# A change to a kernel

A Trainium2 kernel in raw Bass. Each change is traced through the code before it is run; then its result is given, and at the end why.

## The inputs

From the reference program:

~~~python
D_MODEL = 2048
BATCH = 1
SEQ = 256
DEPTH = 4
CHUNK = 64
Q_BLOCK = 128
N_MIXERS = 3
N_A = (DEPTH + 2) // 3
N_B = (DEPTH + 1) // 3
N_C = DEPTH // 3
PLE_DIM = 256
ROPE_THETA = 10000.0
EPS = 1e-6
DA_HEAD_DIM = 128
DA_V_DIM = 2 * DA_HEAD_DIM
DA_HEADS = D_MODEL // DA_V_DIM
DA_WIDTH = DA_HEADS * DA_V_DIM
MLA_NOPE = 128
MLA_ROPE = 64
MLA_V = 128
MLA_HEADS = D_MODEL // MLA_V
MLA_Q_RANK = 512
MLA_KV_RANK = 512
MLA_WIDTH = MLA_HEADS * MLA_V
LRU_WIDTH = D_MODEL
LRU_BLOCKS = 8
LRU_BLOCK = LRU_WIDTH // LRU_BLOCKS
CONV_WIDTH = 4
LRU_C = 8.0
F32 = jnp.float32
DEPTH_2 = 2
N_A_LAYERS = DEPTH_2 // 2
N_B_LAYERS = DEPTH_2 - N_A_LAYERS
SSD_EXPAND = 2
SSD_D_INNER = SSD_EXPAND * D_MODEL
SSD_HEAD_DIM = 64
SSD_N_HEADS = SSD_D_INNER // SSD_HEAD_DIM
SSD_N_GROUPS = 8
SSD_HEADS_PER_GROUP = SSD_N_HEADS // SSD_N_GROUPS
SSD_D_STATE = 128
SSD_CONV_W = 4
SSD_CHUNK = 256
SSD_BC_DIM = SSD_N_GROUPS * SSD_D_STATE
SSD_CONV_DIM = SSD_D_INNER + 2 * SSD_BC_DIM
def setup_inputs(seed=0):
    out = dict(first_inputs(seed))
    for name, value in second_inputs(seed + 1).items():
        if name != "x":
            out[name + "_2"] = value
    return out
def setup_inputs(seed=0):
    import zlib
    import numpy as np
    out = dict(_drawn_inputs(seed))
    spreads = {}
    factors = {'a_lambda_k1': 5.25,
     'a_lambda_q2': 3.025,
     'b_cq_norm': 8.0,
     'b_ckv_norm': 8.0,
     'b_q_nope_norm': 8.0,
     'b_q_rope_norm': 8.0,
     'b_k_nope_norm': 8.0,
     'b_k_rope_norm': 8.0,
     'c_b_a': 41.33,
     'c_b_x': 8.0,
     'ple_norm': 3.669,
     'ada_b_2': 8.0,
     'ln_g_2': 3.936,
     'ln_b_2': 4.018,
     'a_conv_b_2': 8.0,
     'a_D_2': 64.0,
     'a_norm_g_2': 26.151}
    for name, (base, spread) in spreads.items():
        noise = np.random.default_rng([zlib.crc32(name.encode()), seed]).standard_normal(out[name].shape)
        drawn = base * np.exp(spread * noise) if base else spread * noise
        out[name] = __import__('jax').numpy.asarray(drawn.astype(out[name].dtype))
    for name, factor in factors.items():
        out[name] = (out[name] * factor).astype(out[name].dtype)
    return out
~~~

## The kernel

This version passes the check below. Parts that the changes do not touch are left out, as marked.

~~~python
from contextlib import ExitStack, contextmanager
import math
import numpy as np
import concourse.bass as bass
from concourse import mybir
F32 = mybir.dt.float32
F32R = mybir.dt.float32r
I32 = mybir.dt.int32
ALU = mybir.AluOpType
ACT = mybir.ActivationFunctionType
AX = mybir.AxisListType
MUL, ADD, SUB, MAX, MIN = ALU.mult, ALU.add, ALU.subtract, ALU.max, ALU.min
P = 128
SEQ = 256
# ... lines 15 to 20 left out
A_HEADS = 8
B_PAIRS = 8
# ... lines 23 to 42 left out
CONST_PARTS = [("avg_model", P), ("avg_512", P), ("avg_256", P), ("avg_128", P), ("avg_64", P),
               ("ones", P), ("ident", P), ("swap_128", P), ("swap_64", P), ("mask", 3 * P), ("causal", P), ("pick", 64),
# ... lines 45 to 58 left out
def _c_slot(kind, n):
    if kind == "in":
        return n if n < 12 else n + 1
    return 12 + 5 * n if kind == "group" else min(18 + 5 * (n // 4), 32) + n % 4
# ... lines 63 to 65 left out
def _main_slots():
    heads = lambda at: [at + 12 * n + m for n in range(A_HEADS) for m in (0, 2, 3, 5, 6, 8, 9, 11)]
    out = heads(0) + list(range(96, 139)) + [139 + m for m in range(1, 8 * B_PAIRS, 2)] + list(range(203, C_FIRST))
    out += [C_FIRST + _c_slot(*at) for at in C_ORDER] + list(range(C_FIRST + len(C_ORDER), 307))
    return out + heads(307) + list(range(403, 640))
def _ada_slots():
    return ([12 * n + m for n in range(A_HEADS) for m in (1, 4, 7, 10)] + [139 + m for m in range(0, 8 * B_PAIRS, 2)]
            + [307 + 12 * n + m for n in range(A_HEADS) for m in (1, 4, 7, 10)])
def _ada_begins():
    ple = lambda at: [at + 1 + n for n in range(0, DT, 2)] + [at + 17, at + 19, at + 26, at + 28]
    out = [8 * n + 1 for n in range(A_HEADS)] + ple(64)
    out += [107 + 4 * n + m for n in range(B_PAIRS) for m in (2, 3)] + ple(139) + ple(209)
    return out + [243 + 8 * n + 1 for n in range(A_HEADS)] + ple(307) + [454 + 10 * n + m for n in range(DIL_HEADS) for m in (0, 8)]
ADA_BEGINS = _ada_begins()
MAIN_AT, ADA_AT, LOADS = [], [], []
for _n, _at in enumerate(_main_slots()):
    MAIN_AT.append(len(LOADS))
    LOADS.append(("main", _n, _at))
# ... lines 84 to 89 stand in the diff
    def __init__(self, counts, who):
        self.k, self.i, self.per, self.bank = {}, None, {}, 0
        self.counts, self.who = counts, who
    def at(self, name, more=0):
        k = self.k.get(name, 0) + more
        n = self.per.get(name, 0)
        if self.i is None or n == 0:
            return max(k, 0)
        return self.i * n + k
    def next(self, name, n=1):
        self.k[name] = self.k.get(name, 0) + n
        return self.at(name)
    def fours(self, name, more):
        k = (self.k.get(name, 0) + more) // 4
# ... lines 104 to 106 left out
    def loop(self, eng, name, first, last):
        per = self.counts.get((self.who, name), {})
        start = dict(self.k)
        with eng.Fori(first, last) as i:
            self.i, self.per = i, per
            for n, v in per.items():
                self.k[n] = self.k.get(n, 0) - first * v
# ... lines 114 to 118 left out
        self.k = {n: start.get(n, 0) + (last - first) * seen.get(n, 0) for n in set(start) | set(seen)}
# ... lines 120 to 123 left out
def _program(nc, ctx, t, counts):
    def sb(name, shape, dt=F32):
        return ctx.enter_context(nc.sbuf_tensor(name, shape, dt))
    def sem(name):
        return ctx.enter_context(nc.semaphore(name))
# ... lines 129 to 137 left out
    cos_a, sin_a = sb("cos_a", [P, SEQ]), sb("sin_a", [P, SEQ])
# ... lines 139 to 156 left out
            v = v.rearrange("p (a b c) -> p a b c", a=shape[0], b=shape[1])
        return v
    G = [ctx.enter_context(nc.psum_tensor(f"g{n}", [P, 512], F32)) for n in range(2)]
    bN = ctx.enter_context(nc.psum_tensor("norm_bank", [P, 512], F32))
    bR = ctx.enter_context(nc.psum_tensor("rope_bank", [P, 512], F32))
    bT = ctx.enter_context(nc.psum_tensor("turn_bank", [P, 512], F32))
    bS = [ctx.enter_context(nc.psum_tensor(f"score_bank{n}", [P, 512], F32)) for n in range(2)]
    bO = ctx.enter_context(nc.psum_tensor("out_bank", [P, 512], F32))
    small_in = sem("small_in")
    h_in = sem("h_in")
    p_in = sem("p_in")
    landed = [sem(f"landed{n}") for n in range(RAW)]
    hi_ready, lo_ready = sem("hi_ready"), sem("lo_ready")
    half_used = sem("half_used")
# ... lines 171 to 179 stand in the diff
    weighted, mixed, mixed_read, y_ready = sem("weighted"), sem("mixed"), sem("mixed_read"), sem("y_ready")
    clamped, sig_ready = sem("clamped"), sem("sig_ready")
    trig_in, trig_out = sem("trig_in"), sem("trig_out")
    lam_in, lam_sum, lam_exp, lam_ready = sem("lam_in"), sem("lam_sum"), sem("lam_exp"), sem("lam_ready")
    p_ready, p_hi_ready, proj_done = sem("p_ready"), sem("p_hi_ready"), sem("proj_done")
    sq_head = sem("sq_head")
    dve_step, act_step = sem("dve_step"), sem("act_step")
    act_passed, pool_passed = sem("act_passed"), sem("pool_passed")
    soft_in, soft_out = sem("soft_in"), sem("soft_out")
    gates_in, gates_out, chain_in, chain_out = sem("gates_in"), sem("gates_out"), sem("chain_in"), sem("chain_out")
    gated, conv_done = sem("gated"), sem("conv_done")
    split_hi, split_lo = sem("split_hi"), sem("split_lo")
    group_done, group_read = sem("group_done"), sem("group_read")
    ada_in, ada_z = sem("ada_in"), sem("ada_z")
    ada_used, ada_done, mod_done = sem("ada_used"), sem("ada_done"), sem("mod_done")
    swap_in, dt_ready, conved = sem("swap_in"), sem("dt_ready"), sem("conved")
    masked, rows_done, rows_read, decayed = sem("masked"), sem("rows_done"), sem("rows_read"), sem("decayed")
    m_ready, yd_done, s_y_ready, s_sq = sem("m_ready"), sem("yd_done"), sem("s_y_ready"), sem("s_sq")
    s_sum, cb_done, cb_read, gluon = sem("s_sum"), sem("cb_done"), sem("cb_read"), sem("gluon")
    xdt_done, y_scaled = sem("xdt_done"), sem("y_scaled")
    pool_step, scaled_h = sem("pool_step"), sem("scaled_h")
    ln_done, ln_go, ln_sq, mod_x, mod_y = sem("ln_done"), sem("ln_go"), sem("ln_sq"), sem("mod_x"), sem("mod_y")
    d_in, scratch_free = sem("d_in"), sem("scratch_free")
    out_ready, stored = sem("out_ready"), sem("stored")
    def K(name, n=None, rows=P):
        a = CON[name]
        w = dict(CONST_PARTS)[name] if n is None else n
        return con[0:rows, a:a + w]
# ... lines 208 to 210 left out
    at = 0
    qs = view(at, 3, SEQ); at += 3 * SEQ
    sqh = view(at, 2, SEQ); at += 2 * SEQ
    qn = view(at, 2, SEQ); at += 2 * SEQ
    qr = view(at, 4, SEQ); at += 4 * SEQ
# ... lines 216 to 222 left out
    yo = view(at, 512); at += 512
# ... lines 224 to 226 left out
    proj_banks = [[bS[0], bS[1], bR, bT], [bO, bS[0], bS[1], bR]]
# ... lines 228 to 250 left out
    group_banks = (bR, bT, bO, bN)
# ... lines 252 to 262 left out
    s_ac, s_dt = cos_a, sin_a
    s_acm = [cos_b[0:64], cos_b[64:P]]
    s_bc = [sq[:, 0], sq[:, 1]]
    s_xv = [rstd[:], vec[:, 0:SEQ]]
    ln_c = view(0, DT, SEQ)
    d_q, d_k, d_v = view(0, 3, SEQ), view(3 * SEQ, 3, SEQ), view(6 * SEQ, 3, SEQ)
    d_vtok = view(9 * SEQ, 3, 2, P)
    d_s = view(12 * SEQ, 3, 384)
    d_mat = view(12 * SEQ + 1152, 3, 384)
    d_gz, d_zc = cos_a, sin_a
    ple_acc = [view((2 + n) * SEQ, SEQ) for n in range(2)]
    d_acc = [view((21 + n) * SEQ, SEQ) for n in range(2)]
    block = ctx.enter_context(nc.Block())
    @block.sync
    def _(sp):
        c = Steps(counts, "sp")
        sp.dma_start(vec[:], t["vecs"]).then_inc(small_in, 16)
# ... lines 280 to 288 stand in the diff
                    sp.wait_ge(ada_used, k + 1)
            sp.dma_start(raw[n % RAW][:], t["slots"][at]).then_inc(landed[n % RAW], 16)
        sp.wait_ge(out_ready, 1)
        sp.dma_start(t["out"], h[:]).then_inc(stored, 16)
        sp.wait_ge(stored, 16)
    @block.tensor
    def _(pe):
        c = Steps(counts, "pe")
        def slot():
            c.next("slot")
            pe.wait_ge(lo_ready, c.at("slot") * 2 + -1)
            return (c.k["slot"] - 1) % SPLIT
        def second_half():
            pe.wait_ge(lo_ready, c.at("slot") * 2)
# ... lines 303 to 319 left out
        def norm(mats, srcs, need, value):
            pe.wait_ge(factor_ready, c.at("norm"))
            pe.wait_ge(need, value)
            for n, s in enumerate(srcs):
                last = pe.matmul(bN[:, 0:SEQ], mats, s, start=n == 0, stop=n == len(srcs) - 1)
            last.then_inc(norm_summed, 1)
            c.next("norm")
        def norm_pair(mats, srcs):
# ... lines 328 to 331 left out
            last.then_inc(norm_summed, 1)
            c.next("norm")
        def model_norm():
            norm(K("avg_model"), [acc[:]], summed, c.next("sum", DT))
        def rotate(buf, swap, n=1):
            pe.wait_ge(rot_read, c.at("rot"))
            pe.wait_ge(scaled, c.next("scaled", n))
            pe.matmul(bR[:, 0:SEQ], swap, buf, start=True, stop=True).then_inc(rot_done, 1)
            c.next("rot")
        def turn(srcs, need, value):
            pe.wait_ge(turn_read, c.at("turn"))
            pe.wait_ge(need, value)
            for n, s in enumerate(srcs):
                last = pe.transpose(bT[:, n * P:(n + 1) * P], s, K("ident"))
# ... lines 346 to 350 left out
        def mod_columns(accs, fresh=False):
# ... lines 352 to 355 left out
            for e in range(2):
                last = pe.matmul(G[c.bank][:, SEQ + e:SEQ + e + 1], a[:, e * P:(e + 1) * P], K("ones", 1), start=True, stop=True)
# ... lines 358 to 397 left out
                if n in (5, 9, 13):
                    mod_columns(ple_acc)
            gates(*x)
        def a_turn_weights():
            turn([sm[:, 0, 0:P], sm[:, 0, P:2 * P], sm[:, 0, 2 * P:3 * P]], weighted, c.next("weighted"))
        def a_mix():
            pe.wait_ge(turn_read, c.at("turn"))
            pe.wait_ge(y_ready, c.at("mixed"))
            for e in range(2):
                o = bO[:, e * SEQ:(e + 1) * SEQ]
                pe.matmul(o, vtok[:, 0, e * P:(e + 1) * P], pt[:, 0:SEQ], start=True, stop=False)
                last = pe.matmul(o[:, P:SEQ], vtok[:, 1, e * P:(e + 1) * P], pt[:, SEQ:SEQ + P],
                                 start=False, stop=True)
            last.then_inc(mixed, 1)
# ... lines 412 to 421 stand in the diff
                square_tiles(hi, lo, arriving=DT if first and j == 0 else 0)
                if first and j == 0:
                    model_norm()
                if j in (1, 2, 3, 4):
                    norm(K("avg_128"), [sqh[:, (j - 1) % 2]], sq_head, c.next("sq_head"))
                if j == 1 and prev:
                    a_turn_weights()
                if j == 2 and prev:
# ... lines 430 to 440 stand in the diff
                        q, k = qr[:, s], qr[:, 2 + s]
                        pe.matmul(bS[s][:, 0:P], q[:, 0:P], k[:, 0:P], start=True, stop=True)
                        pe.matmul(bS[s][:, P:3 * P], q[:, P:SEQ], k, start=True, stop=True).then_inc(scored, 1)
                    c.next("score_read", 2)
                if j == 4 and odd:
                    mod_columns([acc[:]])
        def layer_a(x, y):
            hi, lo = x
            a_head(hi, lo, False, True, False)
            for n in range(1, A_HEADS):
                a_head(hi, lo, True, False, n % 2 == 1)
            pe.wait_ge(p_ready, c.next("p"))
            w = slot()
            pe.wait_ge(score_read, c.at("score_read"))
            pe.wait_ge(rot_read, c.at("rot"))
# ... lines 456 to 461 left out
            c.next("x", A_HEADS)
            out_and_gates(y, x)
        def b_pair(hi, lo, prev):
# ... lines 465 to 469 left out
            for n in range(4):
                tile(w, range(4 * n, 4 * n + 4), c_hi, c_lo, range(4, 8))
                if n == 1:
                    norm_pair(K("avg_128"), [bsq[:, 0], bsq[:, 1]])
            norm(K("avg_64"), [bsq[:, 2]], sq_head, c.next("sq_head"))
# ... lines 475 to 480 left out
            rotate(bq[:, 2], K("swap_64"), 3)
            norm_pair(K("avg_128"), [bsk[:, 0], bsk[:, 1]])
            turn([bv[:, s, n * P:(n + 1) * P] for s in range(2) for n in range(2)], tile_taken, c.at("tile", -1))
            square_tiles(hi, lo)
            pe.wait_ge(roped, c.next("roped"))
            pe.wait_ge(scaled, c.next("scaled", 2))
# ... lines 487 to 495 left out
        def b_turn_weights():
            turn([b_sm[:, 0, n * P:(n + 1) * P] for n in range(3)], weighted, c.next("weighted"))
            pe.wait_ge(rot_read, c.at("rot"))
            for n in range(3):
                last = pe.transpose(bR[:, n * P:(n + 1) * P], b_sm[:, 1, n * P:(n + 1) * P], K("ident"))
# ... lines 501 to 511 left out
        def layer_b(x, y):
            hi, lo = x
            for n in range(9):
# ... lines 515 to 517 left out
                if n in (4, 8):
                    c.next("sq_head", 4)
                    norm(K("avg_512"), [b_csq[:, n - 4 + m] for m in range(4)], sq_head, c.k["sq_head"])
            norm(K("avg_64"), [bsq[:, 0]], sq_head, c.next("sq_head"))
            rotate(b_cs[:, 0], K("swap_64"))
            c.next("roped")
            pe.wait_ge(x_lo, c.next("x", 8))
            b_pair(hi, lo, False)
            for _ in range(1, B_PAIRS - 1):
# ... lines 527 to 538 left out
            c.next("x", B_PAIRS)
# ... lines 540 to 559 left out
        def layer_c(x, y):
            for s, (kind, n) in enumerate(C_ORDER):
                if kind == "group":
# ... lines 563 to 572 left out
        def s_rows(m):
            pe.wait_ge(masked, c.next("rows"))
            pe.wait_ge(rows_read, c.at("rows", -1))
            ones = K("ones")
            pe.matmul(bR[:, 0:SEQ], ones[0:64], s_acm[0], start=True, stop=True)
# ... lines 578 to 588 left out
        def s_norm():
            norm(K("avg_512"), [acc[:]], s_sum, c.next("s_sum", 4))
        def s_turn_steps():
            turn([s_dt[:, 0:P], s_dt[:, P:SEQ], s_ac[:, 0:P], s_ac[:, P:SEQ]], dt_ready, 1)
        def s_group(prev, first=False):
            for n in range(10):
                j = n - 2
                square_tiles(p_hi, p_lo)
                if first and n == 3:
# ... lines 598 to 614 left out
        def s_project():
            pe.wait_ge(x_lo, c.next("x", 2))
            for _ in range(8):
# ... lines 618 to 620 left out
        def layer_norm():
            pe.wait_ge(tile_taken, c.at("tile"))
            for n in range(DT):
                last = pe.matmul(bR[:, 0:SEQ], K("avg_model"), h[:, n], start=n == 0, stop=n == DT - 1)
            last.then_inc(ln_done, 1)
            pe.wait_ge(factor_ready, c.at("norm"))
            for n in range(DT):
                pe.wait_ge(ln_sq, c.next("ln"))
                last = pe.matmul(bN[:, 0:SEQ], K("avg_model"), ln_c[:, n], start=n == 0, stop=n == DT - 1)
            last.then_inc(norm_summed, 1)
            c.next("norm")
        def layer_s():
            square_tiles(p_hi, p_lo, arriving=DT)
            s_group(False, first=True)
            s_group(True)
            for _ in range(1, S_PAIRS):
# ... lines 637 to 647 left out
        def d_scores(g):
            pe.wait_ge(tile_taken, c.at("tile", -1))
            pe.wait_ge(score_read, c.at("score_read"))
            b = (bS[0], bS[1], bR)[g]
# ... lines 652 to 669 left out
        def d_head(prev, first=False):
            for n in range(10):
                if first and n == 3:
                    pe.wait_ge(x_lo, c.next("x", DT))
                square_tiles(*((p_hi, p_lo) if 3 <= n <= 8 else (q_hi, q_lo)), arriving=DT if first and n == 0 else 0)
# ... lines 675 to 688 left out
        def layer_d():
            d_head(False, first=True)
            for _ in range(1, DIL_HEADS):
# ... lines 692 to 698 left out
            for _ in range(0, 2):
                for _ in range(4):
# ... lines 701 to 705 left out
        pe.matmul(bS[0][:, 0:4], K("ones"), tiny[:, 0:4], start=True, stop=True).then_inc(lam_sum, 1)
# ... lines 707 to 718 left out
    def _(act):
        c = Steps(counts, "act")
        def link(ins):
            ins.then_inc(act_step, 1)
            act.wait_ge(act_step, c.next("act"))
        def hold(sem_, value):
            act.wait_ge(sem_, value)
# ... lines 726 to 732 left out
        def factor_pair():
            act.wait_ge(factor_ready, c.at("norm"))
            act.wait_ge(norm_summed, c.next("norm"))
            link(act.activation(bN[:], bN[:], ACT.Ln, bias=K("eps_6")))
# ... lines 737 to 748 left out
        def tail(n, hi, gain, sem_, value, par):
            hold(sem_, value)
            act.activation(hi[:, n], h[:, n], ACT.Copy, scale=gain).then_inc(x_hi, 1)
            hold(summed, c.at("sum", -1))
            act.activation(sq[:, par], h[:, n], ACT.Square).then_inc(squared, 1)
            c.next("sum")
        def factor(dst, eps="eps_6"):
            act.wait_ge(factor_ready, c.at("norm"))
            act.wait_ge(norm_summed, c.next("norm"))
            link(act.activation(bN[:, SEQ:], bN[:, 0:SEQ], ACT.Ln, bias=K(eps)))
            act.activation(dst, bN[:, SEQ:], ACT.Exp, scale=-0.5).then_inc(factor_ready, 1)
        def factor_out():
            act.wait_ge(factor_ready, c.at("norm"))
            act.wait_ge(norm_summed, c.next("norm"))
            link(act.activation(bT[:, SEQ:], bT[:, 0:SEQ], ACT.Ln, bias=K("eps_6")))
            act.activation(rsn[:, 2], bT[:, SEQ:], ACT.Exp, scale=-0.5).then_inc(factor_ready, 1)
        def sigmoid(buf, sem_, value):
            act.wait_ge(sem_, value)
# ... lines 767 to 812 left out
        def a_square_out():
            act.wait_ge(mixed, c.next("mixed"))
            act.activation(yo, bO[:], ACT.Square).then_inc(mixed_read, 1)
        def a_y_hi(y, i):
            hold(y_ready, c.next("y"))
            act.activation(y[0][:, bass.ds(i * 2, 2), :], yo.rearrange("p (a b) -> p a b", a=2), ACT.Copy).then_inc(x_hi, 1)
# ... lines 819 to 826 left out
        def a_head(y, i, prev, first):
            for j in range(8):
# ... lines 829 to 831 left out
                if first and j == 0:
# ... lines 833 to 835 left out
                if j == 1 and prev:
                    turned(pt, bT[:, 0:384])
# ... lines 838 to 843 left out
                if j in (5, 6):
                    turned(vtok[:, :, (j - 5) * P:(j - 4) * P], bT[:, 0:SEQ].rearrange("p (a b) -> p a b", a=2))
# ... lines 846 to 849 left out
        def layer_a(layer, x, y):
# ... lines 851 to 853 left out
            for i in range(1, A_HEADS):
                a_head(y, i, True, False)
            turned(pt, bT[:, 0:384])
# ... lines 857 to 859 left out
            a_y_hi(y, A_HEADS - 1)
# ... lines 861 to 866 left out
        def b_turned():
            turned(b_sm[:, 0], bT[:, 0:384])
            turned(b_sm[:, 1], bR[:, 0:384])
        def b_pair(y, i, prev, p_of=None):
# ... lines 871 to 887 left out
            turned(b_vtok.rearrange("p a b c -> p (a b c)"), bT[:])
# ... lines 889 to 902 left out
        def layer_b(layer, x, y):
# ... lines 904 to 919 left out
            for i in range(1, B_PAIRS - 1):
                b_pair(y, i, True)
            b_pair(y, B_PAIRS - 1, True, layer)
            b_turned()
            p_slot()
            b_y_hi(y, B_PAIRS - 1)
            c.next("mixed", B_PAIRS)
# ... lines 927 to 956 left out
        def layer_c(layer, x, y):
# ... lines 958 to 962 left out
            for s, (kind, n) in enumerate(C_ORDER):
# ... lines 964 to 969 left out
                if kind == "group":
# ... lines 971 to 983 left out
                if kind == "z":
# ... lines 985 to 995 left out
        def modulated(hi, at, norm=False):
# ... lines 997 to 1020 left out
        def s_group(par, prev, first=False):
            for n in range(10):
                tick()
                if first and n == 0:
                    s_softplus_end()
                if first and 2 <= n <= 5:
# ... lines 1027 to 1038 left out
        def s_project():
            for _ in range(8):
# ... lines 1041 to 1046 left out
        def layer_s():
# ... lines 1048 to 1050 left out
            s_group(0, False, first=True)
            s_group(1, True)
            for _ in range(1, S_PAIRS):
# ... lines 1054 to 1076 left out
        def d_weights(g):
            turned(d_s[:, g], bT[:, 0:384])
        def d_values(g):
            turned(d_vtok[:, g], bT[:, 0:SEQ].rearrange("p (a b) -> p a b", a=2))
# ... lines 1081 to 1102 left out
        def layer_d():
# ... lines 1104 to 1119 left out
            for _ in range(0, 2):
                for _ in range(4):
# ... lines 1122 to 1125 left out
        for n, (sin, half) in enumerate(((sin_a, cos_a), (sin_b, cos_b))):
# ... lines 1127 to 1132 left out
        link(act.activation(b, b, ACT.Exp, scale=-1.0))
        link(act.activation(b, b, ACT.Ln, bias=1.0))
# ... lines 1135 to 1160 left out
    def _(dve):
        c = Steps(counts, "dve")
        def link(ins):
            ins.then_inc(dve_step, 1)
            dve.wait_ge(dve_step, c.next("dve"))
# ... lines 1166 to 1173 left out
        def take(columns=False):
# ... lines 1175 to 1179 left out
            if columns:
                add = vec[:, VEC["ada_b"] + 2 * q:VEC["ada_b"] + 2 * q + 2]
                dve.tensor_tensor(mod[:, 2 * q:2 * q + 2], G[c.bank][:, SEQ:SEQ + 2], add, ADD).then_inc(mod_done, 1)
            c.bank ^= 1
            return g
        def ada_half(accs, half):
# ... lines 1186 to 1188 left out
            if half == 0:
                assert ADA_BEGINS[n] == c.k["slot"] - 1, (n, ADA_BEGINS[n], c.k["slot"])
                dve.wait_ge(landed[at % RAW], (at // RAW + 1) * 16)
                assert e or c.k.get("mod", 0) >= q + 1 - len(accs)
            for b in range(4 * half, 4 * half + 4):
# ... lines 1194 to 1196 left out
                elif b < 7:
                    link(dve.scalar_tensor_tensor(a, w, s, a, MUL, ADD))
                else:
                    dve.scalar_tensor_tensor(a, w, s, a, MUL, ADD).then_inc(ada_used, 1)
# ... lines 1201 to 1210 left out
        def gates(x, gain_at, last):
            for half in range(2):
                if half:
                    p_slot()
                def finish(j):
# ... lines 1216 to 1219 left out
                    dve.tensor_tensor(h[:, n], h[:, n], sg[:, j % 2], ADD).then_inc(res_ready, 1)
                    dve.wait_ge(res_ready, c.next("res"))
                def low(j):
                    n = 8 * half + j
                    if last:
                        x1 = view(0, 2, SEQ)[:, j % 2]
                        link(dve.tensor_scalar(x1, h[:, n], mod[:, DT + n:DT + n + 1], mod[:, n:n + 1], MUL, ADD))
# ... lines 1227 to 1241 left out
        def out_and_gates(layer, x, y):
            a = VEC["ple_norm"] + layer * DT
            for i in range(0, 4):
                for j in range(4):
# ... lines 1246 to 1248 left out
                    dve.tensor_tensor(h[:, n], g, h[:, n], ADD).then_inc(tile_taken, 1)
# ... lines 1250 to 1255 left out
        def a_weigh(j):
# ... lines 1257 to 1263 left out
            for b, (u, v) in enumerate(spans):
                last = dve.scalar_tensor_tensor(sm[:, 0, u:v], sm[:, 1, u:v], tiny[:, 14 + b:15 + b],
                                                sm[:, 0, u:v], MUL, ADD)
# ... lines 1267 to 1270 left out
        def a_finish(j):
# ... lines 1272 to 1274 left out
            link(last)
            for e in range(2):
                last = dve.scalar_tensor_tensor(yo[:, e * SEQ:(e + 1) * SEQ], bO[:, e * SEQ:(e + 1) * SEQ],
                                                tiny[:, 16 + 2 * j + e:17 + 2 * j + e], gz[:, e], MUL, MUL)
            last.then_inc(y_ready, 1)
            dve.wait_ge(y_ready, c.next("y"))
        def a_y_lo(y, i):
            dve.wait_ge(x_hi, c.next("x"))
            y2 = bass.ds(i * 2, 2)
            dve.tensor_tensor(y[1][:, y2, :], yo.rearrange("p (a b) -> p a b", a=2), y[0][:, y2, :], SUB).then_inc(x_lo, 1)
        def a_head(y, i, prev, first, jl, odd):
            for j in range(8):
                begin()
                g = take(columns=j == 5 and odd)
# ... lines 1289 to 1295 stand in the diff
                    dst = vs[:, j - 4]
                else:
                    dst = gz[:, j - 6]
                dve.tensor_tensor(dst, g, rstd[:], MUL).then_inc(tile_taken, 1)
                lo_half(1)
                if j in (2, 3, 4, 5):
                    n = j - 2
                    factor()
                    gain = V("a_q_norm" if n < 2 else "a_k_norm", jl)
                    dve.scalar_tensor_tensor(qn[:, n % 2], qs[:, n % 3], gain, rsn[:, n % 2], MUL, MUL).then_inc(scaled, 1)
# ... lines 1306 to 1315 stand in the diff
                    a_weigh(jl)
                if j == 4 and prev:
                    a_finish(jl)
                if j == 5 and prev:
                    a_y_lo(y, i - 1)
                if j == 7:
                    a_silu(0)
                    for s in range(2):
                        dve.wait_ge(scored, c.next("scored"))
                        dve.scalar_tensor_tensor(sm[:, s], bS[s][:, 0:384], P ** -0.5, K("mask"), MUL, ADD).then_inc(score_read, 1)
                    dve.wait_ge(score_read, c.at("scored"))
                    for s in range(2):
                        dve.tensor_reduce(tiny[:, 4 + 2 * s:5 + 2 * s], sm[:, s, 0:P], AX.X, MAX, negate=True)
                        last = dve.tensor_reduce(tiny[:, 5 + 2 * s:6 + 2 * s], sm[:, s, P:384], AX.X, MAX, negate=True)
# ... lines 1330 to 1332 left out
        def layer_a(layer, x, y):
            jl = 0 if layer == 0 else 1
            a_head(y, 0, False, True, jl, False)
            split_p(layer)
            for i in range(1, A_HEADS):
                a_head(y, i, True, False, jl, i % 2 == 1)
            a_silu(1)
            a_weigh(jl)
            a_finish(jl)
            p_slot()
            a_y_lo(y, A_HEADS - 1)
            c.next("mixed", A_HEADS)
            out_and_gates(layer, x, y)
        def b_scale(buf, gain, fac):
            dve.scalar_tensor_tensor(buf, buf, gain, fac, MUL, MUL).then_inc(scaled, 1)
            c.next("scaled")
        def rope(dst, sin, other):
# ... lines 1350 to 1356 stand in the diff
            for s in range(2):
                last = dve.tensor_tensor(b_gz[:, s], b_gz[:, s], b_zc[:, s], MUL)
            link(last)
            dve.wait_ge(mixed, c.next("mixed"))
            dve.tensor_tensor(b_yo, bO[:], b_gz.rearrange("p a b -> p (a b)"), MUL).then_inc(y_ready, 1)
            dve.wait_ge(y_ready, c.next("y"))
        def b_y_lo(y, i):
            dve.wait_ge(x_hi, c.next("x"))
            y2 = bass.ds(i * 2, 2)
            dve.tensor_tensor(y[1][:, y2, :], b_yo.rearrange("p (a b) -> p a b", a=2), y[0][:, y2, :], SUB).then_inc(x_lo, 1)
        def b_pair(y, i, prev, p_of=None):
            c.bank = 0
            c.next("slot")
            for n in range(3):
# ... lines 1371 to 1397 left out
            rope(b_pe, sin_b[:], b_t2)
# ... lines 1399 to 1411 left out
            for s in range(2):
                dve.wait_ge(scored, c.next("scored"))
                dve.scalar_tensor_tensor(b_sm[:, s], bS[s][:, 0:384], 192 ** -0.5, K("mask"), MUL, ADD).then_inc(score_read, 1)
# ... lines 1415 to 1428 left out
        def layer_b(layer, x, y):
            for n in range(9):
                begin()
                g = take()
                if n == 0:
                    factor()
                dve.tensor_tensor(b_cs[:, n % 2], g, rstd[:], MUL).then_inc(tile_taken, 1)
                lo_half(1)
                if n < 8:
                    name = "b_cq_norm" if n < 4 else "b_ckv_norm"
                    dve.wait_ge(x_hi, c.next("x"))
                    dve.scalar_tensor_tensor(c_lo[:, n], b_cs[:, n % 2], V(name, n % 4), c_hi[:, n], MUL, SUB).then_inc(x_lo, 1)
                    dve.wait_ge(x_lo, c.at("x"))
            c.next("norm", 2)
# ... lines 1443 to 1449 stand in the diff
            b_pair(y, B_PAIRS - 1, True, layer)
            b_weigh()
            ada_half([acc[:]], 1)
            c.bank = 0
            p_slot()
            b_finish()
            b_y_lo(y, B_PAIRS - 1)
            out_and_gates(layer, x, y)
        def softplus(z, e, u, w, l, out):
            softplus_begin(z, u)
            softplus_sum(e, u)
            softplus_end(z, e, u, w, l, out)
        def softplus_begin(z, u):
            dve.scalar_tensor_tensor(u, z, -1.0, z, MUL, MAX).then_inc(soft_in, 1)
        def softplus_sum(e, u):
            dve.wait_ge(soft_out, c.next("soft"))
            dve.tensor_scalar(u, e, 1.0, None, ADD).then_inc(soft_in, 1)
        def softplus_end(z, e, u, w, l, out):
# ... lines 1468 to 1471 left out
            link(dve.tensor_tensor(l, l, e, ADD))
            link(dve.scalar_tensor_tensor(out, z, 0.0, l, MAX, ADD))
# ... lines 1474 to 1477 left out
        def c_gates(g):
            dve.wait_ge(group_done, g + 1)
            for n in (0, 1, 4, 5, 2, 3, 6, 7):
# ... lines 1481 to 1483 left out
                dve.tensor_scalar(dst, group_tile(n), bias, SIG_MIN, ADD, MAX).then_inc(group_read, 1)
# ... lines 1485 to 1498 left out
        def c_scan(g):
            for n in range(4):
                last = dve.tensor_tensor_scan(xc[:, 4 * g + n], rg[:, n], ig[:, n], 0.0, MUL, ADD)
            link(last)
        def layer_c(layer, x, y):
# ... lines 1504 to 1511 left out
            def conv(n):
                xb = xbp[:, n % 2]
                dve.wait_ge(tile_taken, c.at("tile"))
                link(dve.tensor_scalar(xc[:, n], xb[:, 0:SEQ], V("c_conv_w", n), V("c_conv_b", n), MUL, ADD))
                for k in (1, 2):
                    link(dve.scalar_tensor_tensor(xc[:, n], xb[:, k:k + SEQ], V("c_conv_w", DT * k + n), xc[:, n], MUL, ADD))
                dve.scalar_tensor_tensor(xc[:, n], xb[:, 3:3 + SEQ], V("c_conv_w", 3 * DT + n), xc[:, n], MUL, ADD).then_inc(conv_done, 1)
# ... lines 1519 to 1526 left out
            for s, (kind, n) in enumerate(C_ORDER):
                if kind == "z" and n > 1:
# ... lines 1529 to 1536 left out
                if kind == "in":
                    dve.tensor_tensor(xbp[:, n % 2, 3:259], take(), rstd[:], MUL).then_inc(tile_taken, 1)
                if kind == "z":
                    dve.tensor_tensor(c_gz[:, n % 2], take(), rstd[:], MUL).then_inc(tile_taken, 1)
                lo_half(1)
                if kind == "in":
                    conv(n)
                if kind == "z" and n:
                    finish(n - 1)
                if kind == "z" and n == 12:
# ... lines 1547 to 1563 left out
        def s_conv(i, par, n):
# ... lines 1565 to 1574 left out
            link(dve.tensor_scalar(dst, xb[:, 0:SEQ], w(0), vec[:, bass.ds(i * a + (VEC["s_conv_b"] + b), 1)], MUL, ADD))
            for k in (1, 2):
                link(dve.scalar_tensor_tensor(dst, xb[:, k:k + SEQ], w(k), dst, MUL, ADD))
            link(dve.scalar_tensor_tensor(dst, xb[:, 3:3 + SEQ], w(3), dst, MUL, ADD))
# ... lines 1579 to 1583 left out
        def s_y_out(m):
            dve.wait_ge(yd_done, c.next("yd"))
            link(dve.tensor_tensor(s_y[:, m], bO[:, 0:SEQ], s_dx[:, m], ADD))
            dve.tensor_tensor(s_y[:, m], s_y[:, m], s_z[:, m], MUL).then_inc(s_y_ready, 1)
        def s_inputs(i, par, m):
# ... lines 1589 to 1592 left out
            for b in range(2):
                for hh in range(2):
                    head = bass.ds(i * 16 + (8 * par + 2 * m + hh), 1)
                    last = dve.tensor_scalar(s_xdt[:, b, m, 64 * hh:64 * hh + 64], bT[:, b * P + 64 * hh:b * P + 64 * hh + 64],
                                             s_tok[:, b, head], None, MUL)
            last.then_inc(turn_read, 1)
        def s_segments(i, par, m):
            dve.wait_ge(rows_done, c.next("rows"))
            for hh in range(2):
                bank = (bR, bS[1])[hh]
# ... lines 1603 to 1618 left out
        def s_steps(n):
            if n == 0:
                softplus_sum(s_y[:, 0], s_y[:, 1])
            if n == 1:
# ... lines 1623 to 1625 left out
                dve.tensor_tensor_scan(s_ac[:], s_y[:, 1], s_y[:, 0], 0.0, MUL, ADD).then_inc(dt_ready, 1)
            if n == 4:
                dve.wait_ge(turn_done, c.next("turn"))
                dve.tensor_copy(s_tok.rearrange("p a b -> p (a b)"), bT[:]).then_inc(turn_read, 1)
                dve.wait_ge(turn_read, c.at("turn"))
        def s_group(i, par, prev, first=False):
            for n in range(10):
# ... lines 1633 to 1636 left out
                if first:
# ... lines 1638 to 1652 left out
                if n == 7:
                    dve.wait_ge(cb_done, c.next("cb"))
                    dve.tensor_tensor(s_cb[:, 0:P], bS[0][:, 0:P], K("causal"), MUL)
                    dve.tensor_copy(s_cb[:, P:SEQ], bS[0][:, P:SEQ])
                    dve.tensor_tensor(s_cb[:, SEQ:384], bS[0][:, SEQ:384], K("causal"), MUL).then_inc(cb_read, 1)
# ... lines 1658 to 1661 left out
        def project_tile(n, gate, columns=False):
            g = take(columns)
            dve.scalar_tensor_tensor(h[:, n], g, gate, h[:, n], MUL, ADD).then_inc(tile_taken, 1)
# ... lines 1665 to 1672 left out
        def layer_norm(w):
            dve.wait_ge(ln_done, c.next("mean"))
            for n in range(DT):
                dve.tensor_tensor(h[:, n], h[:, n], bR[:, 0:SEQ], SUB).then_inc(ln_go, 1)
            c.next("ln_go", DT)
            factor()
            for i in range(4):
                def low(j):
                    n = i * 4 + j
                    x1 = ln_c[:, j]
                    link(dve.tensor_scalar(x1, h[:, n], mod[:, bass.ds(i * 4 + (64 + j), 1)],
                                           mod[:, bass.ds(i * 4 + (48 + j), 1)], MUL, ADD))
# ... lines 1685 to 1688 left out
                for j in range(4):
# ... lines 1690 to 1692 left out
                    dve.tensor_scalar(h[:, n], h[:, n], vec[:, bass.ds(i * 4 + (VEC["ln_b"] + w * DT + j), 1)],
                                      None, ADD).then_inc(ln_go, 1)
# ... lines 1695 to 1699 left out
        def layer_s():
            c.k["turn"] = 2 * 3 * A_HEADS + 3 * B_PAIRS
# ... lines 1702 to 1706 left out
            dve.tensor_scalar(s_dt[:], g, V("s_dt_bias"), None, ADD).then_inc(tile_taken, 1)
# ... lines 1708 to 1711 left out
            s_group(0, 0, False, first=True)
# ... lines 1713 to 1728 left out
        def d_finish_scores(g, i, par):
            b = (bS[0], bS[1], bR)[g]
            dve.wait_ge(scored, c.next("scored"))
            dve.scalar_tensor_tensor(d_s[:, g], d_mat[:, g], con[:, bass.ds(i * 2 + (CON["slopes"] + 8 * g + par), 1)],
                                     b[:, 0:384], MUL, ADD).then_inc(score_read, 1)
# ... lines 1734 to 1800 left out
        c2 = round((2 * math.pi - c1) * 2 ** 20) / 2 ** 20
        c3 = 2 * math.pi - c1 - c2
        big = 1.5 * 2 ** 23
        for dst, inv in ((sin_a, "inv_128"), (sin_b, "inv_64")):
            link(dve.tensor_scalar(dst[:], ang, K(inv), None, MUL))
            link(dve.tensor_scalar(n_, dst[:], 1 / (2 * math.pi), None, MUL))
            link(dve.tensor_scalar(n_, n_, big, None, ADD))
            link(dve.tensor_scalar(n_, n_, big, None, SUB))
            for cc in (c1, c2, c3):
                link(dve.scalar_tensor_tensor(dst[:], n_, -cc, dst[:], MUL, ADD))
            link(dve.tensor_scalar(dst[:], dst[:], -3.1415925, 3.1415925, MAX, MIN))
        for n, (a, b) in enumerate((("a_lq1", "a_lk1"), ("a_lq2", "a_lk2"))):
            last = dve.tensor_tensor(tiny[:, 2 * n:2 * n + 2], vec[:, VEC[a]:VEC[a] + 2], vec[:, VEC[b]:VEC[b] + 2], MUL)
        link(last)
# ... lines 1815 to 1820 stand in the diff
        b, cv = tiny[:, 48:64], vec[:, VEC["c_vec"]:VEC["c_vec"] + DT]
        dve.tensor_scalar(b, cv, SIG_MIN, None, MAX).then_inc(ada_in, 1)
        scales = vec[:, VEC["ada_b"] + DT:VEC["ada_b"] + 3 * DT], vec[:, VEC["ada_b"] + 4 * DT:VEC["ada_b"] + 6 * DT]
        for s in scales:
            link(dve.tensor_scalar(s, s, 1.0, None, ADD))
        dve.wait_ge(ada_z, 1)
        link(dve.tensor_tensor(b, b, cv, MUL))
        dve.wait_ge(lam_exp, 1)
        for n, layer in enumerate((0, 3)):
            init = 0.8 - 0.6 * math.exp(-0.3 * layer)
            link(dve.tensor_tensor(lam[:, n:n + 1], tiny[:, 6 + n:7 + n], tiny[:, 4 + n:5 + n], SUB))
            link(dve.tensor_scalar(lam[:, n:n + 1], lam[:, n:n + 1], init, None, SUB))
            link(dve.tensor_scalar(tiny[:, 16 + 2 * n:18 + 2 * n],
# ... lines 1834 to 1856 left out
    def _(pool):
        c = Steps(counts, "pool")
        def add_squares(j, n_first):
            pool.wait_ge(squared, c.next("sq"))
            if n_first:
                pool.wait_ge(norm_summed, c.at("model_norm"))
                pool.tensor_copy(acc[:], sq[:, j % 2]).then_inc(summed, 1)
            else:
                pool.wait_ge(summed, c.at("sq", -1))
                pool.tensor_tensor(acc[:], acc[:], sq[:, j % 2], ADD).then_inc(summed, 1)
        def sixteen_squares(norms_before):
# ... lines 1868 to 1871 left out
            for _ in range(1, 4):
# ... lines 1873 to 1879 left out
        def load_p(layer):
            pool.wait_ge(summed, c.at("sq"))
# ... lines 1882 to 1884 left out
                for j in range(8):
                    c.next("tile")
                    clamp(zg[:, j % 2], zg[:, j % 2])
                    if j and not last:
                        add_squares(j - 1, half == 0 and j == 1)
                if not last:
                    add_squares(7, False)
        def out_and_gates(layer):
            if layer != 2:
                pool.wait_ge(ada_done, {0: 4, 1: 18, 3: 34}[layer])
            sixteen_squares(c.k["norm"])
            c.next("tile", DT)
            c.next("norm")
            c.k["model_norm"] = c.k["norm"]
# ... lines 1899 to 1904 stand in the diff
                if j in (2, 3, 4, 5):
# ... lines 1906 to 1911 stand in the diff
        def layer_a(layer):
            c.next("norm")
# ... lines 1914 to 1919 stand in the diff
        def cosine(src):
            pool.tensor_tensor(b_t2, src, cos_b[:], MUL).then_inc(cos_done, 1)
        def b_pair(prev):
            pool.wait_ge(scaled, c.next("scaled", 3))
            cosine(bq[:, 2])
            c.next("scaled", 2)
            for s in range(2):
                c.next("tile", 8 if s == 0 else 1)
                clamp(b_zc[:, s], b_gz[:, s])
            c.next("turn", 3 if prev else 1)
        def layer_b(layer):
            c.next("norm")
            c.next("tile", 9)
            pool.wait_ge(scaled, c.next("scaled"))
            cosine(b_cs[:, 0])
            b_pair(False)
            for _ in range(1, B_PAIRS):
                b_pair(True)
            c.next("norm", 3 + 3 * B_PAIRS)
            c.next("turn", 2)
            out_and_gates(layer)
        def layer_c(layer):
            c.next("norm")
            for kind, n in C_ORDER:
                if kind != "group":
                    c.next("tile")
                if kind == "z":
# ... lines 1947 to 1964 left out
        def s_add_square(m):
            pool.wait_ge(s_sq, c.next("s_sq"))
            pool.wait_ge(s_sum, c.at("s_sq", -1))
            if m == 0:
                pool.wait_ge(norm_summed, c.at("norm"))
# ... lines 1970 to 1972 left out
            else:
                pool.tensor_tensor(acc[:], acc[:], rsn[:, m % 2], ADD).then_inc(s_sum, 1)
# ... lines 1975 to 2005 left out
        def layer_d():
            pool.wait_ge(norm_summed, c.at("norm"))
# ... lines 2008 to 2020 left out
            for _ in range(1, DIL_HEADS):
# ... lines 2022 to 2046 left out
def _layout(i):
    slots = []
    ada = i["ada_w_2"].reshape(2, 2, 8, P, 24, SEQ).transpose(0, 4, 1, 3, 2, 5).reshape(96, P, SLOT * P)
    for layer in range(DEPTH):
        j = layer // 3
        if layer in (0, 3):
            b = _blocks(i["a_w_in"][j]).reshape(4, A_HEADS, 2, DT, P, P).transpose(1, 0, 2, 3, 4, 5)
            main = _slots(b.reshape(-1, P, P))
            mods = ada[64 * j:64 * j + 32]
            slots.append(np.stack([main[0::2], mods, main[1::2]], 1).reshape(-1, P, SLOT * P))
            slots += _ple_slots(i["a_w_out"][j], i["ple_w_gate"][layer], i["ple_w_proj"][layer])
        if layer == 1:
# ... lines 2059 to 2062 left out
            uq = i["b_w_uq"][0].reshape(512, 2 * B_PAIRS, 192)
            uq = [_blocks(np.concatenate([uq[:, 2 * n, :P], uq[:, 2 * n + 1, :P], uq[:, 2 * n, P:], uq[:, 2 * n + 1, P:]], 1))
                  for n in range(B_PAIRS)]
            ukv = _blocks(i["b_w_ukv"][0]).reshape(B_PAIRS, SLOT, P, P)
            for n in range(B_PAIRS):
# ... lines 2068 to 2103 left out
def _vectors(i):
# ... lines 2105 to 2121 left out
    return np.ascontiguousarray(np.concatenate([f[n] for n, _ in VEC_PARTS], 1))
def _constants():
    f = {"avg_model": np.full((P, P), 1 / D), "avg_512": np.full((P, P), 1 / 512),
         "avg_256": np.full((P, P), 1 / 256), "avg_128": np.full((P, P), 1 / 128),
         "avg_64": np.kron(np.eye(2), np.full((64, 64), 1 / 64)), "ones": np.ones((P, P)), "ident": np.eye(P)}
    def swap(half):
# ... lines 2128 to 2132 left out
    f["swap_128"], f["swap_64"] = swap(64), swap(32)
# ... lines 2134 to 2142 left out
    return np.ascontiguousarray(np.concatenate([f[n] for n, _ in CONST_PARTS], 1).astype(np.float32))
# ... lines 2144 to 2154 left out
COUNTS = {
    ('sp', 'slots'): {'slot': 4},
    ('pe', 'a_heads'): {'slot': 12, 'tile': 14, 'norm': 5, 'sq_head': 4, 'scaled': 4, 'rot': 4, 'turn': 3, 'roped': 4, 'score_read': 2, 'weighted': 1, 'mixed': 1, 'mixed_read': 1},
    ('pe', 'outs'): {'tile': 4, 'slot': 4},
    ('pe', 'gates'): {'tile': 4, 'slot': 4},
    ('pe', 'b_pairs'): {'sq_head': 5, 'weighted': 1, 'score_read': 2, 'rot': 1, 'tile': 15, 'slot': 8, 'norm': 3, 'turn': 3, 'scaled': 5, 'roped': 1, 'mixed': 1},
# ... lines 2161 to 2175 left out
    ('dve', 'a_heads'): {'dve': 6, 'x': 1, 'slot': 12, 'tile': 14, 'norm': 5, 'scaled': 4, 'rot': 4, 'sig': 2, 'scored': 2, 'exped': 1, 'y': 1},
    ('dve', 'outs'): {'tile': 4, 'x': 4, 'slot': 4},
    ('dve', 'gates'): {'tile': 4, 'slot': 4, 'sig': 4, 'dve': 4, 'x': 4, 'res': 4},
    ('dve', 'b_pairs'): {'exped': 1, 'tile': 15, 'scaled': 5, 'y': 1, 'dve': 2, 'scored': 2, 'x': 1, 'mixed': 1, 'rot': 1, 'slot': 8, 'norm': 3, 'sig': 2},
# ... lines 2180 to 2185 left out
    ('pool', 'a_heads'): {'tile': 14, 'scaled': 4, 'sig': 2, 'turn': 3},
    ('pool', 'b_pairs'): {'scaled': 5, 'turn': 3, 'sig': 2, 'tile': 15},
# ... lines 2188 to 2191 left out
def kernel(**inputs):
# ... lines 2193 to 2203 left out
    t = {n: nc.dram_tensor(f"in_{n}", a.shape, mybir.dt.from_np(a.dtype), kind="ExternalInput").ap()
         for n, a in arrays.items()}
    t["out"] = nc.dram_tensor("out_h", (P, DT, SEQ), F32, kind="ExternalOutput").ap()
# ... lines 2207 to 2210 left out
~~~

## The check

Each version is built for the chip and then run in the instruction-level simulator with its race detector on. The run must end, and the outputs must be finite and agree with the reference within bounds. A version can fail by a data race, a semaphore race, a deadlock, NaN or inf, wrong values, a read of memory that it has not written, or a refusal by the build. The simulator fills memory that was never written with NaN and refuses most reads of bytes that still belong to an earlier tile.

## Change 1, to the kernel above

~~~diff
--- before.py
+++ after.py
@@ -84,6 +84,12 @@
     if _n - 2 in ADA_BEGINS:
         ADA_AT.append(len(LOADS))
         LOADS.append(("ada", len(ADA_AT) - 1, _ada_slots()[len(ADA_AT) - 1]))
+def _swaps():
+    out = []
+    for first, scaled in ((0, 0), (243, 4 * A_HEADS + 1 + 5 * B_PAIRS)):
+        out += [(first + 8 * i + 2 + n, scaled + 4 * i + n + 1, n) for i in range(A_HEADS) for n in range(4)]
+    return out
+SWAPS = _swaps()
 A_SLOTS = 8 * A_HEADS
 PLE_SLOTS = 1 + DT + 8 + 1 + 8
 class Steps:
@@ -171,9 +177,10 @@
     tile_done, tile_taken = sem("tile_done"), sem("tile_taken")
     x_hi, x_lo = sem("x_hi"), sem("x_lo")
     res_ready = sem("res_ready")
-    squared, summed = sem("squared"), sem("summed")
+    squared, summed, out_summed = sem("squared"), sem("summed"), sem("out_summed")
     norm_summed, factor_ready = sem("norm_summed"), sem("factor_ready")
     rot_done, rot_read = sem("rot_done"), sem("rot_read")
+    swapped = [sem("swapped0"), sem("swapped1")]
     scaled, cos_done, roped = sem("scaled"), sem("cos_done"), sem("roped")
     turn_done, turn_read = sem("turn_done"), sem("turn_read")
     scored, score_read, maxed, exped = sem("scored"), sem("score_read"), sem("maxed"), sem("exped")
@@ -280,9 +287,20 @@
         sp.dma_start(con[:], t["consts"]).then_inc(small_in, 16)
         sp.dma_start(scratch[:, 0:SEQ].bitcast(I32), t["positions"].to_broadcast([P, SEQ])).then_inc(small_in, 16)
         sp.dma_start(h[:], t["x"]).then_inc(h_in, 16)
+        swaps = list(SWAPS)
+        def swap_until(body, step):
+            while swaps and (swaps[0][0], 2) < (body, step):
+                _, value, n = swaps.pop(0)
+                sp.wait_ge(scaled, value)
+                sp.dma_start(qr[0:64, n], qn[64:P, n % 2]).then_inc(swapped[n % 2], 16)
+                sp.dma_start(qr[64:P, n], qn[0:64, n % 2]).then_inc(swapped[n % 2], 16)
         for n, (_, _, at) in enumerate(LOADS):
             if n >= RAW:
                 kind, k, _ = LOADS[n - RAW]
+                if kind == "main":
+                    swap_until(k - 2, 1)
+                else:
+                    swap_until(ADA_BEGINS[k] + 1, 3)
                 if kind == "main":
                     sp.wait_ge(lo_ready, 2 * k + 2)
                 else:
@@ -412,10 +430,8 @@
             c.next("mixed")
         def a_norm_out():
             pe.wait_ge(turn_read, c.at("turn"))
-            pe.wait_ge(mixed_read, c.next("mixed_read"))
-            for n in range(2):
-                last = pe.matmul(bT[:, 0:SEQ], K("avg_256"), yo[:, n * SEQ:(n + 1) * SEQ], start=n == 0, stop=n == 1)
-            last.then_inc(norm_summed, 1)
+            pe.wait_ge(out_summed, c.next("out_summed"))
+            pe.matmul(bT[:, 0:SEQ], K("avg_256"), yo[:, 0:SEQ], start=True, stop=True).then_inc(norm_summed, 1)
             c.next("norm")
         def a_head(hi, lo, prev, first, odd):
             for j in range(8):
@@ -430,11 +446,10 @@
                     a_mix()
                 if j == 3 and prev:
                     a_norm_out()
-                if j in (3, 4, 5, 6):
-                    rotate(qn[:, (j - 3) % 2], K("swap_128"))
                 if j in (5, 6):
                     turn([vs[:, j - 5, 0:P], vs[:, j - 5, P:SEQ]], tile_taken, c.at("tile", -1))
                 if j == 7:
+                    c.next("scaled", 4)
                     pe.wait_ge(roped, c.next("roped", 4))
                     pe.wait_ge(score_read, c.at("score_read"))
                     for s in range(2):
@@ -1289,7 +1304,7 @@
                 if first and j == 0:
                     factor()
                 dve.wait_ge(scaled, c.at("scaled"))
-                dve.wait_ge(roped, c.at("rot"))
+                dve.wait_ge(roped, c.at("rope"))
                 if j < 4:
                     dst = qs[:, j % 3]
                 elif j < 6:
@@ -1306,10 +1321,9 @@
                     c.next("scaled")
                 if j in (3, 4, 5, 6):
                     n = j - 3
-                    dve.wait_ge(rot_done, c.next("rot"))
-                    dve.tensor_tensor(qr[:, n], bR[:, 0:SEQ], sin_a[:], MUL).then_inc(rot_read, 1)
-                    dve.wait_ge(rot_read, c.at("rot"))
-                    dve.wait_ge(cos_done, c.at("rot"))
+                    dve.wait_ge(swapped[n % 2], 32 * c.next(("swap0", "swap1")[n % 2]))
+                    link(dve.tensor_tensor(qr[:, n], qr[:, n], sin_a[:], MUL))
+                    dve.wait_ge(cos_done, c.next("rope"))
                     dve.tensor_tensor(qr[:, n], qr[:, n], t2[:, n % 2], ADD).then_inc(roped, 1)
                 if j == 0 and prev:
                     a_silu(1)
@@ -1350,7 +1364,7 @@
             dve.wait_ge(rot_done, c.next("rot"))
             dve.tensor_tensor(dst, bR[:, 0:SEQ], sin, MUL).then_inc(rot_read, 1)
             dve.wait_ge(rot_read, c.at("rot"))
-            dve.wait_ge(cos_done, c.at("rot"))
+            dve.wait_ge(cos_done, c.next("rope"))
             dve.tensor_tensor(dst, dst, other, ADD).then_inc(roped, 1)
         def b_finish():
             dve.wait_ge(sig_ready, c.next("sig", 2))
@@ -1443,7 +1457,7 @@
             factor()
             b_scale(b_cs[:, 0], V("b_kr"), rsn[:, 0])
             rope(b_kpe, sin_b[:], b_t2)
-            dve.wait_ge(roped, c.at("rot"))
+            dve.wait_ge(roped, c.at("rope"))
             b_pair(y, 0, False)
             for i in range(1, B_PAIRS - 1):
                 b_pair(y, i, True)
@@ -1815,6 +1829,7 @@
         dve.sem_inc(trig_in, 1)
         dve.sem_inc(lam_in, 1)
         dve.wait_ge(trig_out, 2)
+        link(dve.tensor_scalar(sin_a[0:64], sin_a[0:64], -1.0, None, MUL))
         for cos in (cos_a, cos_b):
             link(dve.tensor_tensor(cos[:], cos[:], cos[:], MUL))
             link(dve.tensor_scalar(cos[:], cos[:], -2.0, 1.0, MUL, ADD))
@@ -1899,6 +1914,9 @@
             gates(layer == DEPTH - 1)
             if layer < DEPTH - 1:
                 load_p(layer + 1)
+        def a_add_squares():
+            pool.wait_ge(mixed_read, c.next("mixed_read"))
+            pool.tensor_tensor(yo[:, 0:SEQ], yo[:, 0:SEQ], yo[:, SEQ:], ADD).then_inc(out_summed, 1)
         def a_head(prev):
             for j in range(8):
                 c.next("tile")
@@ -1906,6 +1924,8 @@
                     n = j - 2
                     pool.wait_ge(scaled, c.next("scaled"))
                     pool.tensor_tensor(t2[:, n % 2], qn[:, n % 2], cos_a[:], MUL).then_inc(cos_done, 1)
+                if j == 2 and prev:
+                    a_add_squares()
                 if j in (6, 7):
                     clamp(zc[:, j - 6], gz[:, j - 6])
             c.next("turn", 3 if prev else 2)
@@ -1914,6 +1934,7 @@
             a_head(False)
             for _ in range(1, A_HEADS):
                 a_head(True)
+            a_add_squares()
             c.next("norm", 5 * A_HEADS)
             c.next("turn")
             out_and_gates(layer)
~~~

### Trace

1. Hunks, in order.
 - `_swaps` lists (body, value of `scaled`, n) for both A layers.
 - New semaphores: `out_summed`, `swapped0`, `swapped1`.
 - SP now issues two half-swap DMAs, qn to qr, between the weight loads.
 - PE `a_norm_out` does one matmul on `yo[:, 0:SEQ]`, waiting on `out_summed`.
 - PE loses `rotate` in A (bank bR) and takes `c.next("scaled", 4)` at j = 7.
 - DVE uses counter `rope` for `roped` and `cos_done`, and multiplies qr by sin_a in place. B's `rope` and layer_b follow.
 - DVE negates `sin_a[0:64]`.
 - Pool adds the two halves of yo, at j = 2 and once after the heads.

2. Values in SWAPS. Head 0 gives (2,1,0), (3,2,1), (4,3,2), (5,4,3); head 7 starts (58,29,0). DVE increments `scaled` once per n in j = 2..5, so head i, n reaches 4i+n+1. Layer B adds one for `b_scale(b_cs[:, 0]...)` and 5 per pair (COUNTS has `'scaled': 5`), 41 in all, so the second A layer starts from 32+41 = 73. The expression `4 * A_HEADS + 1 + 5 * B_PAIRS` is 73. Printed layer C code increments none. Body 243 agrees with `243 + 8 * n + 1` in `_ada_begins`. The values match.

3. Does SP block on a swap that needs a load stuck behind it? Before the wait on main k, SP flushes bodies up to k-3, then waits `lo_ready` at 2k+2. PE needs both halves of slot k before tile k, and DVE takes tile k in body k before its own `lo_half(1)`, so slot k is split in body k-1 at the latest. If that is body k-2 as the diff assumes, DVE reaches it after waiting for swaps up to body k-4, whose DMAs are flushed. If it were body k-1, the last swap wait before it is the one in body k-2, for the swap of body k-3, also flushed. Either way the event does not depend on an unissued swap.

4. The reverse direction: a flushed swap waits `scaled` of body b ≤ k-3, which DVE reaches before the event SP would wait for anyway. The load behind it is therefore not held longer than before. First trip: swap (2,1,0) goes out before the wait on main 5; DVE needs it in body 3. Last trip: body 58+3 = 61 is flushed before main 64; the second layer's last, 304, before main 307. LOADS runs to about 640 main entries, so the list empties.

5. The ada branch: k with ADA_BEGINS 8n+1 flushes bodies up to 8n+2, then waits `ada_used`. Suspicion: if the second half of the ada work lay in body 8n+4 or later, DVE would first need the swap of body 8n+3, unissued, and stop. The placement of `ada_half` in a_head is left out. The diff's `(ADA_BEGINS[k] + 1, 3)` puts it in body 8n+2, after `scaled`; bodies 8n+2 and 8n+3 are both safe. This stays a small open risk.

6. qn: who overwrites what a DMA reads? DVE writes qn[n%2] for n = 2 at j = 4. At j = 3 it waited `swapped[0]` for 32, and n = 3 at j = 5 follows the wait on `swapped[1]` at j = 4. For the next head, j = 2 follows the waits at j = 5 and 6. Pool's read is covered by `cos_done` at `c.next("rope")`. Every overwrite is behind both readers.

7. qr: DMA writes for head i+1 against PE reads for head i. The DMA waits `scaled` 4(i+1)+1. DVE issues that increment after its two `dve.wait_ge(scored, c.next("scored"))` at j = 7, and the second matmul on each bank carries that increment; matmuls complete in program order, as the Trainium skill states for TensorE. DVE's own add into qr is finished because PE waited `roped` before scoring. This is ordered through DVE.

8. Semaphore counts. Each swap posts 16 + 16 on one semaphore and DVE waits 32 times the count. The Trainium skill warns that two DMAs in flight on one semaphore make partial values meaningless; here the waited value is the full total of both. The next pair on that semaphore is issued only after `scaled` n+2, which DVE increments after the earlier wait. No other increment can meet the wait.

9. DVE in-place: `link(dve.tensor_tensor(qr[:, n], qr[:, n], sin_a[:], MUL))` waits for completion before the add, so the same-engine read-after-write is fenced. t2[n%2] is rewritten by Pool after `scaled` n+2, and DVE waits `roped` at `c.at("rope")` in that body before scaling. The t2 reuse is covered.

10. Counters after splitting rot. PE now counts rot only in B, `rot_done` comes only from B, and DVE's `rot` counts only in `rope`. In B, `cos_done` and `roped` use `rope`: 32 from A, then one per call. PE's `roped` count is still 4 per head. PE's `scaled` advances 4 at j = 7, so B's `rotate` waits 33. Without A's rotates bR is idle in A's heads, and the wait before the p tiles remains satisfiable.

11. Values: qr[0:64] gets q[64:128] and qr[64:] gets q[0:64]; sin_a negated on 0..63 gives the usual half rotation. The body of `swap` is left out, so its sign is taken from the form. sin_a is reused later as `s_dt` and `d_zc`, after both A layers; B uses sin_b. The negation follows `dve.wait_ge(trig_out, 2)`; the ACT lines that write sin_a are left out, but the sine must be taken after the half-angle read of the same buffer.

12. yo: ACT writes squares and increments `mixed_read`; Pool waits, adds SBUF halves, increments `out_summed`; PE reads. DVE's later write of yo in a_finish follows the norm, thus PE and Pool. PE's lost wait on `mixed_read` still reaches it through Pool, so bO's ACT read stays ordered before the next a_mix. Calls: 7 inside heads plus 1 after, 8 per layer, matching 8 squares.

13. Could Pool stall DVE? At j = 2 Pool does cos for n = 0, then waits `mixed_read`. DVE needs `cos_done` for n = 1 only at j = 4. In the passing code DVE at j = 3 already needed a rotate that PE issued after a_norm_out, which waited `mixed_read`; so that value arrives without DVE passing j = 3. No cycle. Cos for n = 1 follows.

14. Scratch aliasing: qr covers 7·SEQ to 11·SEQ; other views there are left out. The DMA's first write in each A layer follows `scaled`, which is behind the norm of that head on PE and ACT, close to the old point. Operands are legal: HWDGE SBUF to SBUF with dim 0 as partitions, Pool on SBUF only, three more semaphores.

15. Weighing: no printed line yields a fault. The riskiest new access is the SP DMA into qr, closed for PE by the `scored` waits ahead of `scaled`, and for qn by `swapped`. What remains is the hidden ada placement (hang) and hidden scratch views (race). The forecast is a pass.

Verdict before the run: it passes the check (chance of passing: 83 in 100).

### Result

The version passed the check. It also gave the right result on a Trainium2 chip.

## Why change 1 passed

A near version failed with a semaphore race:

~~~text
SemaphoreRace: SP (I-78) increments semaphore 122:swapped from 32 to 48 and is not ordered after DVE (I-38533)'s wait for it >= 32, which can be met by SP (I-69) (incremented it to 16), SP (I-70) (incremented it to 32) and also by SP (I-70) (incremented it to 32) and this update: on hardware the wait may pass after either.
~~~

From that version to this one:

~~~diff
--- before.py
+++ after.py
@@ -180,5 +180,6 @@
     squared, summed, out_summed = sem("squared"), sem("summed"), sem("out_summed")
     norm_summed, factor_ready = sem("norm_summed"), sem("factor_ready")
-    rot_done, rot_read, swapped = sem("rot_done"), sem("rot_read"), sem("swapped")
+    rot_done, rot_read = sem("rot_done"), sem("rot_read")
+    swapped = [sem("swapped0"), sem("swapped1")]
     scaled, cos_done, roped = sem("scaled"), sem("cos_done"), sem("roped")
     turn_done, turn_read = sem("turn_done"), sem("turn_read")
@@ -292,6 +293,6 @@
                 _, value, n = swaps.pop(0)
                 sp.wait_ge(scaled, value)
-                sp.dma_start(qr[0:64, n], qn[64:P, n % 2]).then_inc(swapped, 16)
-                sp.dma_start(qr[64:P, n], qn[0:64, n % 2]).then_inc(swapped, 16)
+                sp.dma_start(qr[0:64, n], qn[64:P, n % 2]).then_inc(swapped[n % 2], 16)
+                sp.dma_start(qr[64:P, n], qn[0:64, n % 2]).then_inc(swapped[n % 2], 16)
         for n, (_, _, at) in enumerate(LOADS):
             if n >= RAW:
@@ -1321,5 +1322,5 @@
                 if j in (3, 4, 5, 6):
                     n = j - 3
-                    dve.wait_ge(swapped, c.next("swap", 32))
+                    dve.wait_ge(swapped[n % 2], 32 * c.next(("swap0", "swap1")[n % 2]))
                     link(dve.tensor_tensor(qr[:, n], qr[:, n], sin_a[:], MUL))
                     dve.wait_ge(cos_done, c.next("rope"))
~~~

The riskiest place is the completion count of the two half-swap DMAs. DVE scales n = 1 at j = 3, incrementing `scaled` to 2, before it waits for swap 0 in that same step. So SP may issue swap 1 while swap 0 is still in flight.

In the near version both swaps increment one `swapped`, and DVE waits with `dve.wait_ge(swapped, c.next("swap", 32))`. The message says SP (I-78) raises it from 32 to 48 without being ordered after DVE's wait for 32, which SP (I-69) and SP (I-70) should meet. I-78 is likely a half of swap 1. The rule comes from the message. The Trainium skill's DMA page gives the chip's reason: engines finish independently, so a later DMA's early increments can fill an earlier count.

Here `.then_inc(swapped[n % 2], 16)` puts neighbouring swaps on different semaphores. The next pair on `swapped0` is swap 2, behind `sp.wait_ge(scaled, value)` with value 3. DVE gives that increment at j = 4, after its wait at j = 3. Swap 3 follows likewise at j = 5, and the next head's swap 0 at its j = 2, after the wait at j = 5. Each wait is for the full total, 32 per swap.

The trace in hindsight. The forecast was right, and step 8 decided it: full totals, and reuse of a semaphore only after DVE's earlier wait.

Step 4 is false in "about 640 main entries". The main list has 64 + 43 + 32 + 104 + 64 + 237 = 544 entries; 640 is reached only with the 96 ada loads. Its conclusion stands, since 307 lies below 544.

Step 3 left open which slot `lo_half(1)` splits, since its body is not printed, and step 5 rested on the unprinted placement of `ada_half` in `a_head`. Step 11 rested on the unprinted body of `swap` and the ACT sine lines, step 12 on the unprinted start of `a_finish`, and step 14 on unprinted scratch views. The passing run settles these for the hang, the sign and the races in the simulator; the chip run confirms the right result.

To carry over. When DMAs issued one after another signal a consumer, check whether the next DMA can be issued before the consumer's wait for the previous one. If it can, and its increments are not ordered after those that the wait counts either, give them separate semaphores or one wait for the full total of both, each semaphore reused only behind an event the consumer signals after its wait or behind the increments which that wait counts.
